# A change to a kernel

A Trainium2 kernel in Tile. Each change is traced through the code before it is run; then its result is given, and at the end why.

## The inputs

From the reference program:

~~~python
D_MODEL = 1024
BATCH = 1
SEQ = 128
DEPTH = 2
DEC_BATCH = 1
DEC_SEQ = 1024
PAST_LEN = 128
GRID_W = 64
N_MIXERS = 2
N_A = (DEPTH + 1) // 2
N_B = DEPTH // 2
HG_HEADS = 8
HG_DK = D_MODEL // HG_HEADS
HG_DV = D_MODEL // HG_HEADS
SCAN_CHUNK = 64
MIX_CHUNK = 128
ROWS_PER_CHUNK = MIX_CHUNK // GRID_W
CM_GROUPS = 8
CM_GROUP_W = D_MODEL // CM_GROUPS
D_FF = 4 * D_MODEL
N_MOD = 6
EPS = 1e-6
kernel_name = "hybrid_hgrn2_chunkmlp_diffusion_step"
_first_inputs = setup_inputs
_narrow_inputs = setup_inputs
~~~

The reference program's inputs, by name, type and shape:

~~~text
x_prompt: float32 [1, 128, 1024]
x_sample: float32 [1, 1024, 1024]
state_hgrn: float32 [1, 1, 2, 8, 128, 128]
c: float32 [1, 1024]
c_ctx: float32 [1024]
ada_w: float32 [2, 1024, 6144]
ada_b: float32 [2, 6144]
norm_mix_g: float32 [2, 1024]
norm_mlp_g: float32 [2, 1024]
mlp_w1: float32 [2, 1024, 4096]
mlp_w2: float32 [2, 4096, 1024]
hgrn_w_in: float32 [1, 1024, 5120]
hgrn_lb_logits: float32 [2, 2, 1024]
hgrn_onorm_g: float32 [1, 8, 128]
hgrn_w_out: float32 [1, 1024, 1024]
cm_w_in: float32 [1, 1024, 2048]
cm_ln_g: float32 [1, 1024]
cm_ln_b: float32 [1, 1024]
cm_w_s: float32 [1, 8, 128, 128]
cm_b_s: float32 [1, 8, 128]
cm_w_out: float32 [1, 1024, 1024]
final_norm_g: float32 [1024]
~~~

## The kernel

This version passes the check below.

~~~python
from contextlib import ExitStack
import concourse.bass as bass
import concourse.tile as tile
from concourse import mybir
from concourse._compat import with_exitstack
F32 = mybir.dt.float32
F32R = mybir.dt.float32r
U8 = mybir.dt.uint8
AF = mybir.ActivationFunctionType
ALU = mybir.AluOpType
PSUM = bass.MemoryType.PSUM
EPS = 1e-6
T = 1152
NC = 9
TB = 384
NTB = 3
KD = 8
V_NORM_MIX = 0
V_NORM_MLP = 16
V_FINAL = 32
V_LN_G = 40
V_LN_B = 48
V_ONORM = 56
V_LOGIT = 64
V_COND = 96
V_ADA_B = 112
V_COLS = 208
def cut(t, off, dims):
    a = t[:]
    return bass.AP(a.tensor, a.offset + off, [list(a.ap[0])] + [list(d) for d in dims])
@with_exitstack
def kernel_body(
    ctx: ExitStack,
    tc: tile.TileContext,
    xT: bass.AP,
    vecs: bass.AP,
    state: bass.AP,
    ada_w: bass.AP,
    w_in: bass.AP,
    w_out: bass.AP,
    w1: bass.AP,
    w2: bass.AP,
    cw_u: bass.AP,
    cw_v: bass.AP,
    cw_out: bass.AP,
    w_s: bass.AP,
    b_s: bass.AP,
    ident: bass.AP,
    sel: bass.AP,
    masks: bass.AP,
    yT: bass.AP,
    new_state: bass.AP,
):
    nc = tc.nc
    const = ctx.enter_context(tc.tile_pool(name="const", bufs=1))
    big = ctx.enter_context(tc.tile_pool(name="big", bufs=1))
    wpool = ctx.enter_context(tc.tile_pool(name="wpool", bufs=2))
    scr = ctx.enter_context(tc.tile_pool(name="scr", bufs=4))
    psum = ctx.enter_context(tc.tile_pool(name="psum", bufs=4, space=PSUM))
    vec_sb = const.tile([128, V_COLS], F32, name="vec_sb")
    nc.sync.dma_start(out=vec_sb, in_=vecs)
    id_sb = const.tile([128, 128], F32, name="id_sb")
    sel_sb = const.tile([128, 2], F32, name="sel_sb")
    mask_sb = const.tile([128, 7, 128], U8, name="mask_sb")
    ones_d = const.tile([128, 128], F32, name="ones_d")
    ones_h = const.tile([128, 128], F32, name="ones_h")
    eps_sb = const.tile([128, 1], F32, name="eps_sb")
    sc32 = const.tile([128, KD, 32], F32, name="sc32")
    sgc = const.tile([128, KD, 2], F32, name="sgc")
    mod = const.tile([128, 2, 48, 2], F32, name="mod")
    amod = const.tile([128, 4, KD, 2], F32, name="amod")
    lb = const.tile([128, 16], F32, name="lb")
    oml = const.tile([128, 16], F32, name="oml")
    lbm = const.tile([128, 16], F32, name="lbm")
    nc.vector.memset(ones_d, 1.0 / 1024.0)
    nc.vector.memset(ones_h, 1.0 / 128.0)
    nc.vector.memset(eps_sb, EPS)
    nc.vector.memset(sc32, 0.0)
    conds = vec_sb[:, V_COND:V_COND + 16].rearrange("p (k c) -> p k c", c=2)
    nc.scalar.activation(sgc, conds, AF.Sigmoid)
    nc.vector.tensor_tensor(out=sc32[:, :, 0:2], in0=conds, in1=sgc, op=ALU.mult)
    xtiles = {}
    def alloc_x():
        for k in range(KD):
            t = big.tile([128, T], F32, tag="X", name=f"x{k}", bufs=KD)
            xtiles[k] = t
    def ptile(name):
        return big.tile([128, TB], F32R, tag="P", name=name, bufs=48)
    def stile(name, n=TB):
        return scr.tile([128, n], F32, tag="s", name=name)
    def zps(name):
        return psum.tile([128, TB], F32, tag="z", name=name)
    def gps(name):
        return psum.tile([128, TB], F32, tag="g", name=name, bufs=3)
    def ranges(j):
        return [(0, 128, 0), (128, TB, 1)] if j == 0 else [(0, TB, 1)]
    def tbs(j):
        return slice(j * TB, (j + 1) * TB)
    specs = []
    for h in range(8):
        for sect in (3, 0, 1, 2, 4) if h == 0 else (4, 3, 0, 1, 2):
            specs.append((w_in[sect * 8 + h], [KD, 128], nc.gpsimd))
    for part in range(2):
        for p in range(4):
            specs.append((w_out[part, p], [2, 4, 128], nc.vector if part == 0 else nc.gpsimd))
    def mlp_specs(l):
        for b in range(8):
            for n in range(4):
                specs.append((w1[l, 4 * b + n], [KD, 128], nc.gpsimd if b == 0 else nc.vector))
            for p in range(4):
                specs.append((w2[l, b, p], [2, 4, 128], nc.gpsimd if b == 7 else nc.vector))
    mlp_specs(0)
    for half in range(2):
        for kp in range(4):
            specs.append((cw_v[half, kp], [2, 512], nc.gpsimd if half == 0 else nc.vector))
    for g in range(8):
        specs.append((cw_u[g], [KD, 128], nc.vector))
    for n in range(8):
        specs.append((cw_out[n], [KD, 128], nc.vector if n < 4 else nc.gpsimd))
    mlp_specs(1)
    wextra = []
    wrot = [0]
    raws = {}
    whl = {}
    wstate = {"load": 0, "split": 0, "use": 0}
    def w_load():
        i = wstate["load"]
        if i >= len(specs):
            return
        src, shape, _ = specs[i]
        raw = wpool.tile([128] + shape, F32, tag="raw", name="wraw", bufs=2)
        nc.sync.dma_start(out=raw, in_=src)
        raws[i] = raw
        wstate["load"] += 1
    def w_split():
        i = wstate["split"]
        if i >= len(specs):
            return
        if wstate["load"] <= i:
            w_load()
        _, shape, eng = specs[i]
        if wextra:
            wrot[0] = (wrot[0] + 1) % 5
            pool, sfx = (wextra[0], "x") if wrot[0] < 3 else (wpool, "")
        else:
            pool, sfx = wpool, ""
        raw = raws.pop(i)
        hi = pool.tile([128] + shape, F32R, tag="wh" + sfx, name="whi")
        lo = pool.tile([128] + shape, F32R, tag="wl" + sfx, name="wlo")
        nc.scalar.activation(hi, raw, AF.Copy)
        eng.tensor_tensor(out=lo, in0=raw, in1=hi.bitcast(F32), op=ALU.subtract)
        whl[i] = (hi, lo)
        wstate["split"] += 1
        w_load()
    def w_next():
        i = wstate["use"]
        wstate["use"] += 1
        while wstate["split"] <= i:
            w_split()
        return whl.pop(i)
    def w_ahead(depth=None):
        d = depth if depth is not None else (4 if wextra else 1)
        n = 0
        while wstate["split"] < wstate["use"] + d and n < 2:
            w_split()
            n += 1
    def mm3(ps, wh, wl, act, n):
        for k in range(n):
            ah, al = act(k)
            nc.tensor.matmul(ps, wh(k), ah, start=(k == 0), stop=False)
            nc.tensor.matmul(ps, wh(k), al, start=False, stop=False)
            nc.tensor.matmul(ps, wl(k), ah, start=False, stop=(k == n - 1))
    def mm_k(ps, w, act):
        mm3(ps, lambda k: w[0][:, k, :], lambda k: w[1][:, k, :], act, KD)
    def mm_p(ps, w, n2, act):
        mm3(ps, lambda k: w[0][:, n2, k, :], lambda k: w[1][:, n2, k, :], act, 4)
    def split(dst_h, dst_l, src, eng):
        nc.scalar.activation(dst_h, src, AF.Copy)
        eng.tensor_tensor(out=dst_l, in0=src, in1=dst_h.bitcast(F32), op=ALU.subtract)
    def ada_load(l, s, kp):
        raw = wpool.tile([128, 2, 512], F32, tag="raw", name="adar", bufs=2)
        nc.sync.dma_start(out=raw, in_=ada_w[l, s, kp])
        return raw
    def ada_gen(slabs):
        todo = [(l, s, kp) for l, s in slabs for kp in range(4)]
        raw = ada_load(*todo[0])
        ps = None
        for i, (l, s, kp) in enumerate(todo):
            yield
            if kp == 0:
                ps = psum.tile([128, 512], F32, tag="n", name="adaps", bufs=1)
            for k2 in range(2):
                kk = 2 * kp + k2
                g = kk % 4
                nc.tensor.matmul(ps[32 * g:32 * g + 32, :], sc32[:, kk, :], raw[:, k2, :],
                                 start=(kk < 4), stop=(kk >= 4))
            if i + 1 < len(todo):
                raw = ada_load(*todo[i + 1])
            if kp == 3:
                sbs = []
                for hf in range(2):
                    sb = stile("adas", 256)
                    nc.scalar.activation(sb, ps[:, hf * 256:(hf + 1) * 256], AF.Copy)
                    sbs.append(sb)
                yield
                pt = psum.tile([128, 4, 2], F32, tag="n", name="adapt", bufs=1)
                for q in range(4):
                    nc.tensor.matmul(pt[:, q, :], sbs[q // 2][:, (q % 2) * 128:(q % 2 + 1) * 128], sel_sb,
                                     start=True, stop=True)
                c0 = V_ADA_B + 48 * l + 4 * s
                nc.vector.tensor_tensor(out=mod[:, l, 4 * s:4 * s + 4, :], in0=pt,
                                        in1=vec_sb[:, c0:c0 + 4].unsqueeze(2).to_broadcast([128, 4, 2]), op=ALU.add)
    def make_a(i):
        l, sub = divmod(i, 2)
        sc = mod[:, l, 24 * sub + 8:24 * sub + 16, :]
        g0 = (V_NORM_MIX if sub == 0 else V_NORM_MLP) + 8 * l
        g = vec_sb[:, g0:g0 + 8].unsqueeze(2).to_broadcast([128, 8, 2])
        nc.vector.scalar_tensor_tensor(out=amod[:, i], in0=sc, scalar=1.0, in1=g, op0=ALU.add, op1=ALU.mult)
    accs = {}
    def sq_step(j, k):
        xs = xtiles[k][:, tbs(j)]
        if k == 0:
            acc = scr.tile([128, TB], F32, tag="acc", name="acc", bufs=1)
            nc.scalar.activation(acc, xs, AF.Square)
            accs[j] = acc
        else:
            sq = stile("sq")
            nc.scalar.activation(sq, xs, AF.Square)
            nc.gpsimd.tensor_tensor(out=accs[j], in0=accs[j], in1=sq, op=ALU.add)
    rstds = {}
    def rms_fin(j):
        ss = psum.tile([128, TB], F32, tag="n", name="ss", bufs=1)
        nc.tensor.matmul(ss, ones_d, accs.pop(j), start=True, stop=True)
        r = scr.tile([128, TB], F32, tag="rstd", name="rstd", bufs=1)
        nc.scalar.activation(r, ss, AF.Sqrt, bias=eps_sb[:, 0:1])
        nc.vector.reciprocal(r, r)
        rstds[j] = r
    H = {}
    def norm_k(i, j, k):
        l, sub = divmod(i, 2)
        r = rstds[j]
        t = stile("nt")
        hh = ptile("hh")
        hl = ptile("hl")
        for a, b, c in ranges(j):
            sl = slice(j * TB + a, j * TB + b)
            av = amod[:, i, k, c:c + 1]
            bv = mod[:, l, 24 * sub + k, c:c + 1]
            nc.vector.scalar_tensor_tensor(out=t[:, a:b], in0=xtiles[k][:, sl], scalar=av, in1=r[:, a:b],
                                           op0=ALU.mult, op1=ALU.mult)
            nc.scalar.activation(hh[:, a:b], t[:, a:b], AF.Identity, bias=bv)
            nc.vector.scalar_tensor_tensor(out=hl[:, a:b], in0=t[:, a:b], scalar=bv,
                                           in1=hh[:, a:b].bitcast(F32), op0=ALU.add, op1=ALU.subtract)
        H[k, j] = (hh, hl)
    def norm_gen(i, j):
        rms_fin(j)
        yield
        for k in range(KD):
            norm_k(i, j, k)
            yield
    def drain(g):
        for _ in g:
            pass
    def step(g):
        next(g, None)
    def hact(j):
        return lambda k: H[k, j]
    def resid(l, m, n, j, ps):
        for a, b, c in ranges(j):
            xs = xtiles[n][:, j * TB + a:j * TB + b]
            g = mod[:, l, 8 * m + n, c:c + 1]
            nc.vector.scalar_tensor_tensor(out=xs, in0=ps[:, a:b], scalar=g, in1=xs, op0=ALU.mult, op1=ALU.add)
    def idle():
        return iter(())
    def first_groups(body, pend):
        ws = [w_next()]
        for j in range(NTB):
            for i in range(3):
                if j == 0 and i > 0:
                    ws.append(w_next())
                body(i, ws[i], j)
                if j == 2:
                    w_ahead()
                step(pend)
                step(pend)
                if j == 1 and i == 2:
                    drain(pend)
    def tail_groups(bodies, make_norm, per_step):
        pend = idle()
        for j in range(NTB):
            for n, body in enumerate(bodies):
                step(pend)
                body(j)
                for _ in range(per_step if n else per_step - 1):
                    step(pend)
                if j == NTB - 1:
                    w_ahead()
            drain(pend)
            pend = make_norm(j)
        return pend
    with tc.manual_schedule():
        alloc_x()
        for j in range(NTB):
            for k in range(KD):
                nc.sync.dma_start(out=xtiles[k][:, tbs(j)], in_=xT[k, :, tbs(j)])
        nc.sync.dma_start(out=sel_sb, in_=sel)
        ada = ada_gen([(0, 2), (0, 3), (0, 0), (0, 1)])
        for k in range(KD):
            sq_step(0, k)
        for _ in ada:
            pass
        make_a(0)
        w_load()
        w_split()
        nc.sync.dma_start(out=id_sb, in_=ident)
        for lev in range(7):
            mk = stile("mk", 128)
            nc.sync.dma_start(out=mk, in_=masks[:, lev, :])
            nc.vector.tensor_copy(mask_sb[:, lev, :], mk)
        l0 = vec_sb[:, V_LOGIT:V_LOGIT + 16]
        l1 = vec_sb[:, V_LOGIT + 16:V_LOGIT + 32]
        nc.vector.tensor_tensor(out=lbm, in0=l0, in1=l1, op=ALU.max)
        nc.vector.tensor_tensor(out=lb, in0=l0, in1=lbm, op=ALU.subtract)
        nc.vector.tensor_tensor(out=oml, in0=l1, in1=lbm, op=ALU.subtract)
        nc.scalar.activation(lb, lb, AF.Exp)
        nc.scalar.activation(oml, oml, AF.Exp)
        nc.vector.tensor_tensor(out=oml, in0=oml, in1=lb, op=ALU.add)
        nc.vector.reciprocal(lbm, oml)
        nc.vector.tensor_tensor(out=lb, in0=lb, in1=lbm, op=ALU.mult)
        nc.vector.tensor_scalar(out=oml, in0=lb, scalar1=-1.0, scalar2=1.0, op0=ALU.mult, op1=ALU.add)
        drain(norm_gen(0, 0))
        def start_norms():
            for j in (1, 2):
                for k in range(KD):
                    sq_step(j, k)
                yield
                g = norm_gen(0, j)
                for _ in g:
                    yield
        pend0 = start_norms()
        OG = {}
        ogt = {}
        with tc.tile_pool(name="gla", bufs=1, reuse_waits="tile") as gla:
            def z_groups(h):
                st = {}
                def silu(dst):
                    def f(j, ps):
                        s = stile("sig")
                        nc.scalar.activation(s, ps, AF.Sigmoid)
                        nc.vector.tensor_tensor(out=dst[:, tbs(j)], in0=ps, in1=s, op=ALU.mult)
                    return f
                def vtok(vt):
                    def f(j, ps):
                        s = stile("vT")
                        nc.scalar.activation(s, ps, AF.Copy)
                        return lambda: vtr(vt, j, s)
                    return f
                def vtr(vt, j, s):
                    tp = gps("vtp")
                    for c in range(3):
                        nc.tensor.transpose(tp[:, c * 128:(c + 1) * 128], s[:, c * 128:(c + 1) * 128], id_sb)
                    nc.scalar.activation(vt[:, 3 * j:3 * j + 3, :], tp.rearrange("p (c v) -> p c v", v=128), AF.Copy)
                def gate(F, d):
                    def f(j, ps):
                        Fs = F[:, d, tbs(j)]
                        nc.scalar.activation(Fs, ps, AF.Sigmoid)
                        nc.gpsimd.tensor_scalar(out=Fs, in0=Fs, scalar1=oml[:, 8 * d + h:8 * d + h + 1],
                                                scalar2=lb[:, 8 * d + h:8 * d + h + 1], op0=ALU.mult, op1=ALU.add)
                    return f
                evs = {}
                def begin(sect):
                    w = w_next()
                    if sect == 4:
                        og = big.tile([128, T], F32, tag="X", name=f"og{h}", bufs=KD)
                        ogt[h] = og
                        st["og"] = og
                        ev = silu(og)
                    elif sect == 3:
                        st["v"] = gla.tile([128, NC, 128], F32, tag="vtok", name="vtok", bufs=2)
                        ev = vtok(st["v"])
                    elif sect == 0:
                        st["q"] = gla.tile([128, T], F32, tag="q", name="q")
                        ev = silu(st["q"])
                    else:
                        if sect == 1:
                            st["F"] = gla.tile([128, 2, T], F32, tag="F", name="F")
                        ev = gate(st["F"], sect - 1)
                    evs[sect] = (w, ev)
                if h == 0:
                    seq = [(3, 0), (0, 0), (3, 1), (0, 1), (3, 2), (0, 2)]
                    seq += [(sect, j) for sect in (1, 2, 4) for j in range(NTB)]
                else:
                    seq = [(sect, j) for sect in (4, 3, 0, 1, 2) for j in range(NTB)]
                post = None
                for sect, j in seq:
                    if sect not in evs:
                        begin(sect)
                    w, ev = evs[sect]
                    ps = zps("zps")
                    mm_k(ps, w, hact(j))
                    if post:
                        post()
                    post = ev(j, ps)
                    if (j == 0 and h + j + (sect in (1, 2, 4)) > 0) or (h == 0 and sect == 3 and j == 2):
                        w_ahead()
                    yield st
                if post:
                    post()
            order = [(0, 0), (1, 2), (0, 1), (1, 1), (0, 2), (1, 0)]
            def gla_gen(h, st):
                q, F, vt, og = st["q"], st["F"], st["v"], st["og"]
                K = gla.tile([128, 2, T], F32, tag="K", name="K")
                Q = gla.tile([128, 2, T], F32, tag="Q", name="Q")
                A = gla.tile([128, NC, 128], F32, tag="A", name="A")
                TT = gla.tile([128, T + T // 2], F32, tag="TT", name="TT")
                for j in range(NTB):
                    nc.gpsimd.tensor_scalar(out=K[:, :, tbs(j)], in0=F[:, :, tbs(j)], scalar1=-1.0, scalar2=1.0,
                                            op0=ALU.mult, op1=ALU.add)
                ks = gla.tile([128, T], F32, tag="km", name="ks", bufs=2)
                nc.vector.tensor_tensor(out=ks, in0=K[:, 0, :], in1=K[:, 1, :], op=ALU.add)
                nc.vector.tensor_tensor(out=Q[:, 0, :], in0=q, in1=F[:, 1, :], op=ALU.mult)
                nc.vector.tensor_tensor(out=Q[:, 1, :], in0=q, in1=F[:, 0, :], op=ALU.mult)
                def kmix(hh):
                    return cut(K, 0, [[2 * hh, T // (2 * hh)], [T + hh, 2], [1, hh]])
                def kview(km, hh):
                    return km.rearrange("p (b two i) -> p b two i", two=2, i=hh)
                km = gla.tile([128, T], F32, tag="km", name="km", bufs=2)
                nc.scalar.activation(kview(km, 1), kmix(1), AF.Copy)
                yield
                yield
                for j in range(NTB):
                    ps = gps("aps")
                    for c in range(3):
                        t0 = (3 * j + c) * 128
                        nc.tensor.matmul(ps[:, c * 128:(c + 1) * 128], ks[:, t0:t0 + 128], q[:, t0:t0 + 128],
                                         start=True, stop=True)
                    nc.scalar.activation(A[:, 3 * j:3 * j + 3, :], ps.rearrange("p (c t) -> p c t", t=128), AF.Copy)
                yield
                Tcur, t0c = F, 0
                hh = 1
                for lev in range(7):
                    nb = T // (2 * hh)
                    n = T // hh
                    Tn, t0n = TT, (0 if lev % 2 == 0 else T)
                    pss = []
                    for j in range(NTB):
                        ps = gps("lps")
                        pss.append(ps)
                        for c in range(3):
                            t0 = (3 * j + c) * 128
                            qm = cut(Q, t0, [[2 * hh, 64 // hh], [T + hh, 2], [1, hh]])
                            nc.tensor.matmul(ps[:, c * 128:(c + 1) * 128], km[:, t0:t0 + 128], qm,
                                             start=True, stop=True)
                    nc.gpsimd.tensor_tensor(out=cut(Tn, t0n, [[1, n]]), in0=cut(Tcur, t0c, [[2, n]]),
                                            in1=cut(Tcur, t0c + 1, [[2, n]]), op=ALU.mult)
                    nc.vector.tensor_tensor(out=kmix(hh), in0=kview(km, hh),
                                            in1=cut(Tcur, t0c + 1, [[2, nb], [n - 1, 2], [0, hh]]), op=ALU.mult)
                    if lev < 6:
                        km = gla.tile([128, T], F32, tag="km", name="km", bufs=2)
                        nc.scalar.activation(kview(km, 2 * hh), kmix(2 * hh), AF.Copy)
                    q0 = cut(Q, 0, [[2 * hh, nb], [1, hh]])
                    q1 = cut(Q, T + hh, [[2 * hh, nb], [1, hh]])
                    nc.vector.tensor_tensor(out=q0, in0=q0, in1=cut(Tcur, t0c + n + 1, [[2, nb], [0, hh]]), op=ALU.mult)
                    nc.vector.tensor_tensor(out=q1, in0=q1, in1=cut(Tcur, t0c, [[2, nb], [0, hh]]), op=ALU.mult)
                    for j in range(NTB):
                        nc.vector.copy_predicated(A[:, 3 * j:3 * j + 3, :],
                                                  mask_sb[:, lev:lev + 1, :].to_broadcast([128, 3, 128]),
                                                  pss[j].rearrange("p (c t) -> p c t", t=128))
                    Tcur, t0c = Tn, t0n
                    hh *= 2
                    yield
                S = []
                for d in range(2):
                    Sd = gla.tile([128, 8, 128], F32, tag="km", name=f"S{d}", bufs=2)
                    S.append(Sd)
                    nc.sync.dma_start(out=Sd[:, 0 if d == 0 else 7, :], in_=state[d, h])
                for part in range(2):
                    for d, j in order[3 * part:3 * part + 3]:
                        tp = gps("ktp")
                        for c in range(3):
                            t0 = (3 * j + c) * 128
                            nc.tensor.transpose(tp[:, c * 128:(c + 1) * 128], K[:, d, t0:t0 + 128], id_sb)
                        nc.scalar.activation(K[:, d, tbs(j)], tp, AF.Copy)
                    yield
                for part in range(2):
                    for d, j in order[3 * part:3 * part + 3]:
                        ups = gps("ups")
                        cs = [3 * j + c for c in range(3)]
                        cs = [c for c in cs[::-1] if c != 1] if d == 1 else [c for c in cs if c != 8]
                        for c in cs:
                            nc.tensor.matmul(ups[:, (c % 3) * 128:(c % 3 + 1) * 128], K[:, d, c * 128:(c + 1) * 128],
                                             vt[:, c, :], start=True, stop=True)
                        for c in cs:
                            u = ups[:, (c % 3) * 128:(c % 3 + 1) * 128]
                            if c == 0:
                                so = stile("so", 128)
                                nc.scalar.activation(so, u, AF.Copy)
                                nc.sync.dma_start(out=new_state[d, h], in_=so)
                                continue
                            i0 = c - 1
                            i1 = i0 + 1 if d == 0 else i0 - 1
                            dc = TT[:, 9 * d + c:9 * d + c + 1]
                            nc.vector.scalar_tensor_tensor(out=S[d][:, i1, :], in0=S[d][:, i0, :], scalar=dc, in1=u,
                                                           op0=ALU.mult, op1=ALU.add)
                    yield
                osqs = {}
                def o_part(j):
                    ops = gps("ops")
                    for c in range(3):
                        ci = 3 * j + c
                        o = ops[:, c * 128:(c + 1) * 128]
                        tk = slice(ci * 128, (ci + 1) * 128)
                        nc.tensor.matmul(o, vt[:, ci, :], A[:, ci, :], start=True, stop=(ci == 0))
                        if ci > 0:
                            nc.tensor.matmul(o, S[0][:, ci - 1, :], Q[:, 1, tk], start=False, stop=False)
                            nc.tensor.matmul(o, S[1][:, ci - 1, :], Q[:, 0, tk], start=False, stop=True)
                    ogs = og[:, tbs(j)]
                    osq = stile("osq")
                    nc.scalar.activation(osq, ops, AF.Square)
                    nc.vector.scalar_tensor_tensor(out=ogs, in0=ops, scalar=vec_sb[:, V_ONORM + h:V_ONORM + h + 1],
                                                   in1=ogs, op0=ALU.mult, op1=ALU.mult)
                    osqs[j] = osq
                def o_norm(j):
                    ogs = og[:, tbs(j)]
                    ss = gps("oss")
                    nc.tensor.matmul(ss, ones_h, osqs[j], start=True, stop=True)
                    r = stile("orstd")
                    nc.scalar.activation(r, ss, AF.Sqrt, bias=eps_sb[:, 0:1])
                    nc.vector.reciprocal(r, r)
                    nc.vector.tensor_tensor(out=ogs, in0=ogs, in1=r, op=ALU.mult)
                o_part(0)
                o_part(1)
                yield
                o_norm(0)
                o_part(2)
                o_norm(1)
                o_norm(2)
                yield
            def split_og(h, j):
                oh = ptile("oh")
                ol = ptile("ol")
                split(oh, ol, ogt[h][:, tbs(j)], nc.gpsimd)
                OG[h, j] = (oh, ol)
            def out_group(part, w, np_, n2, j):
                ps = zps("wops")
                mm_p(ps, w, n2, lambda k: OG[4 * part + k, j])
                resid(0, 2, 2 * np_ + n2, j, ps)
            ada = ada_gen([(0, s) for s in range(4, 12)])
            cur = idle()
            prev = idle()
            slot = 0
            for h in range(8):
                for st in z_groups(h):
                    step(prev)
                    step(cur)
                    if slot % 3 == 1:
                        step(ada)
                    if h == 0:
                        for _ in range(5):
                            step(pend0)
                    slot += 1
                drain(prev)
                prev, cur = cur, gla_gen(h, st)
                step(cur)
            drain(ada)
            make_a(1)
            for j in range(NTB):
                for h in range(4):
                    split_og(h, j)
            alloc_x()
            for k in range(4):
                nc.sync.dma_start(out=xtiles[k], in_=xT[k])
            for np_ in range(3):
                w = w_next()
                for n2 in range(2):
                    for j in range(NTB):
                        out_group(0, w, np_, n2, j)
                        if j == 0 and n2 == 0:
                            w_ahead()
                        step(prev)
                        step(cur)
                        if np_ == 1 and n2 == 0:
                            for h in range(4, 7):
                                split_og(h, j)
                            if j == 2:
                                for k in range(4, 7):
                                    nc.sync.dma_start(out=xtiles[k], in_=xT[k])
            drain(prev)
            drain(cur)
            for j in range(NTB):
                split_og(7, j)
            nc.sync.dma_start(out=xtiles[7], in_=xT[7])
        rest = ctx.enter_context(tc.tile_pool(name="rest", bufs=3, reuse_waits="tile"))
        wextra.append(rest)
        w = w_next()
        for n2 in range(2):
            for j in range(NTB):
                out_group(0, w, 3, n2, j)
                w_ahead()
        ws = {}
        def wo_body(np_, n2):
            def f(j):
                if np_ not in ws:
                    ws[np_] = w_next()
                out_group(1, ws[np_], np_, n2, j)
                sq_step(j, 2 * np_ + n2)
            return f
        pend = tail_groups([wo_body(p, n2) for p in range(4) for n2 in range(2)], lambda j: norm_gen(1, j), 2)
        def mlp(l, pend, make_norm, yp, ada):
            hid = {}
            def a_body(n, w, j):
                ps = zps("aps1")
                mm_k(ps, w, hact(j))
                rl = stile("rl")
                nc.scalar.activation(rl, ps, AF.Relu)
                sq = stile("sqh")
                nc.scalar.activation(sq, rl, AF.Square)
                hh = yp.tile([128, TB], F32R, tag="Y", name="hidh")
                hl = yp.tile([128, TB], F32R, tag="Y", name="hidl")
                split(hh, hl, sq, nc.vector)
                hid[n % 4, j] = (hh, hl)
            def b_body(w, np_, n2, j):
                ps = zps("bps")
                mm_p(ps, w, n2, lambda k: hid[k, j])
                resid(l, 5, 2 * np_ + n2, j, ps)
            for blk in range(8):
                if blk == 0:
                    first_groups(a_body, pend)
                    todo = [3]
                else:
                    todo = range(4 * blk, 4 * blk + 4)
                for n in todo:
                    w = w_next()
                    for j in range(NTB):
                        a_body(n, w, j)
                        if j == 0:
                            w_ahead()
                        step(ada)
                if blk < 7:
                    for np_ in range(4):
                        w = w_next()
                        for n2 in range(2):
                            for j in range(NTB):
                                b_body(w, np_, n2, j)
                                if j == 0 and n2 == 0:
                                    w_ahead()
                        step(ada)
                else:
                    ws = {}
                    def t_body(np_, n2):
                        def f(j):
                            if np_ not in ws:
                                ws[np_] = w_next()
                            b_body(ws[np_], np_, n2, j)
                            sq_step(j, 2 * np_ + n2)
                        return f
                    drain(ada)
                    if l == 0:
                        make_a(2)
                        make_a(3)
                    return tail_groups([t_body(p, n2) for p in range(4) for n2 in range(2)], make_norm, 2)
        with tc.tile_pool(name="y0", bufs=24, reuse_waits="tile") as yp:
            pend = mlp(0, pend, lambda j: norm_gen(2, j), yp, ada_gen([(1, s) for s in range(12)]))
        def gmlp(gm, pend):
            v = gm.tile([128, NC, 1024], F32, name="v")
            for half in range(2):
                ws = [w_next()]
                for c in range(NC):
                    j, o = divmod(c, 3)
                    ps = psum.tile([128, 512], F32, tag="z", name="vps")
                    for k in range(KD):
                        if len(ws) <= k // 2:
                            ws.append(w_next())
                        wh, wl = ws[k // 2]
                        ah = H[k, j][0][:, o * 128:(o + 1) * 128]
                        al = H[k, j][1][:, o * 128:(o + 1) * 128]
                        nc.tensor.matmul(ps, ah, wh[:, k % 2, :], start=(k == 0), stop=False)
                        nc.tensor.matmul(ps, ah, wl[:, k % 2, :], start=False, stop=False)
                        nc.tensor.matmul(ps, al, wh[:, k % 2, :], start=False, stop=(k == KD - 1))
                    nc.scalar.activation(v[:, c, half * 512:(half + 1) * 512], ps, AF.Gelu_apprx_tanh)
                    if half == 0 and c < 6:
                        step(pend)
                        step(pend)
                        if c == 5:
                            drain(pend)
                    if c >= 1:
                        w_ahead(1)
                    if half == 1 and o == 2:
                        ln(gm, v, j)
            return v
        def ln(gm, v, j):
            mv = gm.tile([128, 3, 2], F32, tag="mv", name="mv", bufs=1)
            for i in range(3):
                bs = gm.tile([128, 2, 6], F32, tag="bs", name="bs", bufs=1)
                for q in range(2):
                    nc.vector.bn_stats(out=bs[:, q, :], in_=v[:, 3 * j + i, q * 512:(q + 1) * 512])
                nc.vector.bn_aggr(out=mv[:, i, :], in_=bs)
            rs = gm.tile([128, 3], F32, tag="lnr", name="lnr", bufs=1)
            nc.scalar.activation(rs, mv[:, :, 1], AF.Sqrt, bias=eps_sb[:, 0:1])
            nc.vector.reciprocal(rs, rs)
            for i in range(3):
                vc = v[:, 3 * j + i, :]
                nc.vector.tensor_scalar(out=vc, in0=vc, scalar1=mv[:, i, 0:1], scalar2=rs[:, i:i + 1],
                                        op0=ALU.subtract, op1=ALU.mult)
        def gmlp2(gm, v):
            US = {}
            c3 = "p (c t) -> p c t"
            def spatial(g, j, u, wsg, bias):
                sp = gps("sps")
                for c in range(3):
                    nc.tensor.matmul(sp[:, c * 128:(c + 1) * 128], v[:, 3 * j + c, g * 128:(g + 1) * 128], wsg,
                                     start=True, stop=True)
                s = stile("s")
                nc.vector.scalar_tensor_tensor(out=s.rearrange(c3, t=128), in0=sp.rearrange(c3, t=128),
                                               scalar=vec_sb[:, V_LN_G + g:V_LN_G + g + 1],
                                               in1=bias.unsqueeze(1).to_broadcast([128, 3, 128]),
                                               op0=ALU.mult, op1=ALU.add)
                us = v[:, 3 * j:3 * j + 3, g * 128:(g + 1) * 128]
                nc.vector.tensor_tensor(out=us, in0=s.rearrange(c3, t=128), in1=u.rearrange(c3, t=128), op=ALU.mult)
            def us_split(g, j):
                uh = ptile("uh")
                ul = ptile("ul")
                src = v[:, 3 * j:3 * j + 3, g * 128:(g + 1) * 128]
                nc.scalar.activation(uh.rearrange(c3, t=128), src, AF.Copy)
                eng = nc.gpsimd if g % 4 == 3 else nc.vector
                eng.tensor_tensor(out=ul.rearrange(c3, t=128), in0=src, in1=uh.bitcast(F32).rearrange(c3, t=128),
                                  op=ALU.subtract)
                US[g, j] = (uh, ul)
            for g in range(8):
                w = w_next()
                wsg = gm.tile([128, 128], F32, tag="wsg", name="wsg", bufs=1)
                nc.sync.dma_start(out=wsg, in_=w_s[g])
                bsg = gm.tile([128, 128], F32, tag="bsg", name="bsg", bufs=1)
                nc.sync.dma_start(out=bsg, in_=b_s[g:g + 1, :].to_broadcast([128, 128]))
                bias = bsg
                for j in range(NTB):
                    ps = zps("ups")
                    mm_k(ps, w, hact(j))
                    u = stile("u")
                    nc.scalar.activation(u, ps, AF.Gelu_apprx_tanh)
                    if j == 0:
                        w_ahead()
                        rps = psum.tile([128, 128], F32, tag="g", name="rowsum", bufs=3)
                        nc.tensor.matmul(rps, ones_h, wsg, start=True, stop=True)
                        nc.vector.scalar_tensor_tensor(out=bias, in0=rps, scalar=lnb[:, g:g + 1],
                                                       in1=bsg, op0=ALU.mult, op1=ALU.add)
                    spatial(g, j, u, wsg, bias)
                    if g == 7:
                        for gg in range(8):
                            us_split(gg, j)
            def o_body(n, w, j):
                ps = zps("cops")
                mm_k(ps, w, lambda k: US[k, j])
                resid(1, 2, n, j, ps)
            for n in range(5):
                w = w_next()
                for j in range(NTB):
                    o_body(n, w, j)
                    if j == 0:
                        w_ahead()
                    if j == 1:
                        sq_step(0, n)
            ws = {}
            def t_body(i):
                def f(j):
                    if i not in ws:
                        ws[i] = w_next()
                    o_body(5 + i, ws[i], j)
                    if j > 0:
                        for k in ((0, 1), (2, 3), (4,))[i]:
                            sq_step(j, k)
                    sq_step(j, 5 + i)
                return f
            return tail_groups([t_body(i) for i in range(3)], lambda j: norm_gen(3, j), 3)
        lnb = const.tile([128, KD], F32, name="lnb")
        nc.vector.tensor_scalar(out=lnb, in0=vec_sb[:, V_LN_B:V_LN_B + 8], scalar1=128.0, scalar2=None, op0=ALU.mult)
        with tc.tile_pool(name="gm", bufs=1, reuse_waits="tile") as gm:
            v = gmlp(gm, pend)
            pend = gmlp2(gm, v)
        def final_gen(j):
            rms_fin(j)
            yield
            r = rstds[j]
            for k in range(KD):
                y = stile("y")
                nc.vector.scalar_tensor_tensor(out=y, in0=xtiles[k][:, tbs(j)],
                                               scalar=vec_sb[:, V_FINAL + k:V_FINAL + k + 1], in1=r,
                                               op0=ALU.mult, op1=ALU.mult)
                nc.sync.dma_start(out=yT[k, :, tbs(j)], in_=y)
                yield
        with tc.tile_pool(name="y1", bufs=24, reuse_waits="tile") as yp:
            drain(mlp(1, pend, final_gen, yp, idle()))
def _layout(i):
    import numpy as np
    def f(a):
        return np.ascontiguousarray(a)
    def cols(a):
        return a.reshape(-1, 128).T
    out = {}
    x = np.concatenate([i["x_prompt"][0], i["x_sample"][0]], axis=0)
    out["xT"] = f(x.T.reshape(KD, 128, T))
    cond = np.stack([cols(i["c_ctx"]), cols(i["c"][0])], axis=2).reshape(128, 16)
    out["vecs"] = f(np.concatenate([
        cols(i["norm_mix_g"]), cols(i["norm_mlp_g"]), cols(i["final_norm_g"]),
        cols(i["cm_ln_g"][0]), cols(i["cm_ln_b"][0]), cols(i["hgrn_onorm_g"][0]),
        cols(i["hgrn_lb_logits"]), cond, cols(i["ada_b"])], axis=1))
    out["state"] = f(i["state_hgrn"][0, 0])
    out["ada_w"] = f(i["ada_w"].reshape(2, 4, 2, 128, 12, 512).transpose(0, 4, 1, 3, 2, 5))
    out["w_in"] = f(i["hgrn_w_in"][0].reshape(8, 128, 40, 128).transpose(2, 1, 0, 3))
    out["w_out"] = f(i["hgrn_w_out"][0].reshape(2, 4, 128, 4, 2, 128).transpose(0, 3, 2, 4, 1, 5))
    out["w1"] = f(i["mlp_w1"].reshape(2, 8, 128, 32, 128).transpose(0, 3, 2, 1, 4))
    out["w2"] = f(i["mlp_w2"].reshape(2, 8, 4, 128, 4, 2, 128).transpose(0, 1, 4, 3, 5, 2, 6))
    cw = i["cm_w_in"][0]
    out["cw_u"] = f(cw[:, :1024].reshape(8, 128, 8, 128).transpose(2, 1, 0, 3))
    out["cw_v"] = f(cw[:, 1024:].reshape(4, 2, 128, 2, 512).transpose(3, 0, 2, 1, 4))
    out["cw_out"] = f(i["cm_w_out"][0].reshape(8, 128, 8, 128).transpose(2, 1, 0, 3))
    out["w_s"] = f(i["cm_w_s"][0].transpose(0, 2, 1))
    out["b_s"] = f(i["cm_b_s"][0])
    out["ident"] = np.eye(128, dtype=np.float32)
    sel = np.zeros((128, 2), np.float32)
    sel[0::32, 0] = 1.0
    sel[1::32, 1] = 1.0
    out["sel"] = sel
    s = np.arange(128)[:, None, None]
    t = np.arange(128)[None, None, :]
    h = (1 << np.arange(7))[None, :, None]
    out["masks"] = f(((s // (2 * h) == t // (2 * h)) & (s // h != t // h)).astype(np.float32))
    return out
_OUTS = [("yT", (KD, 128, T)), ("new_state", (2, 8, 128, 128))]
def kernel(**inputs):
    import numpy as np
    import concourse.bacc as bacc
    from concourse.bass_utils import run_bass_kernel_spmd
    nc = bacc.Bacc("TRN2", target_bir_lowering=False, num_devices=1)
    arrays = _layout({k: np.asarray(v) for k, v in inputs.items()})
    args = [nc.dram_tensor(n, a.shape, mybir.dt.from_np(a.dtype), kind="ExternalInput").ap() for n, a in arrays.items()]
    for n, shape in _OUTS:
        args.append(nc.dram_tensor(n, shape, F32, kind="ExternalOutput").ap())
    with tile.TileContext(nc) as tc:
        kernel_body(tc, *args)
    r = run_bass_kernel_spmd(nc, [arrays], core_ids=[0]).results[0]
    y = np.ascontiguousarray(r["yT"].reshape(1024, T).T)
    return y[:128].reshape(1, 128, 1024), y[128:].reshape(1, 1024, 1024), r["new_state"].reshape(1, 1, 2, 8, 128, 128)
~~~

## The check

Each version is built for the chip and then run in the instruction-level simulator with its race detector on. The run must end, and the outputs must be finite and agree with the reference within bounds. A version can fail by a data race, a semaphore race, a deadlock, NaN or inf, wrong values, a read of memory that it has not written, or a refusal by the build. The simulator fills memory that was never written with NaN and refuses most reads of bytes that still belong to an earlier tile. Tile gives a tile its slot at its first write; tiles of one tag take their slots in the order in which the code first writes them, while other ready work may be reordered; a deadlock over slots is found when the kernel is built.

## Change 1, to the kernel above

~~~diff
--- before.py
+++ after.py
@@ -140,8 +140,8 @@
             w_load()
         _, shape, eng = specs[i]
         if wextra:
-            wrot[0] = (wrot[0] + 1) % 5
-            pool, sfx = (wextra[0], "x") if wrot[0] < 3 else (wpool, "")
+            wrot[0] = (wrot[0] + 1) % 4
+            pool, sfx = (wextra[0], "x") if wrot[0] < 2 else (wpool, "")
         else:
             pool, sfx = wpool, ""
         raw = raws.pop(i)
@@ -159,7 +159,7 @@
             w_split()
         return whl.pop(i)
     def w_ahead(depth=None):
-        d = depth if depth is not None else (4 if wextra else 1)
+        d = depth if depth is not None else (3 if wextra else 1)
         n = 0
         while wstate["split"] < wstate["use"] + d and n < 2:
             w_split()
@@ -177,25 +177,29 @@
     def split(dst_h, dst_l, src, eng):
         nc.scalar.activation(dst_h, src, AF.Copy)
         eng.tensor_tensor(out=dst_l, in0=src, in1=dst_h.bitcast(F32), op=ALU.subtract)
+    ada_pool = [wpool, "raw", 2]
     def ada_load(l, s, kp):
-        raw = wpool.tile([128, 2, 512], F32, tag="raw", name="adar", bufs=2)
+        pool, tag, bufs = ada_pool
+        raw = pool.tile([128, 2, 512], F32, tag=tag, name="adar", bufs=bufs)
         nc.sync.dma_start(out=raw, in_=ada_w[l, s, kp])
         return raw
-    def ada_gen(slabs):
+    def ada_gen(slabs, depth=1, tag="n"):
         todo = [(l, s, kp) for l, s in slabs for kp in range(4)]
-        raw = ada_load(*todo[0])
+        bufs = 1 if tag == "n" else 4
+        ahead = [ada_load(*t) for t in todo[:depth]]
         ps = None
         for i, (l, s, kp) in enumerate(todo):
             yield
             if kp == 0:
-                ps = psum.tile([128, 512], F32, tag="n", name="adaps", bufs=1)
+                ps = psum.tile([128, 512], F32, tag=tag, name="adaps", bufs=bufs)
+            raw = ahead.pop(0)
             for k2 in range(2):
                 kk = 2 * kp + k2
                 g = kk % 4
                 nc.tensor.matmul(ps[32 * g:32 * g + 32, :], sc32[:, kk, :], raw[:, k2, :],
                                  start=(kk < 4), stop=(kk >= 4))
-            if i + 1 < len(todo):
-                raw = ada_load(*todo[i + 1])
+            if i + depth < len(todo):
+                ahead.append(ada_load(*todo[i + depth]))
             if kp == 3:
                 sbs = []
                 for hf in range(2):
@@ -203,7 +207,7 @@
                     nc.scalar.activation(sb, ps[:, hf * 256:(hf + 1) * 256], AF.Copy)
                     sbs.append(sb)
                 yield
-                pt = psum.tile([128, 4, 2], F32, tag="n", name="adapt", bufs=1)
+                pt = psum.tile([128, 4, 2], F32, tag=tag, name="adapt", bufs=bufs)
                 for q in range(4):
                     nc.tensor.matmul(pt[:, q, :], sbs[q // 2][:, (q % 2) * 128:(q % 2 + 1) * 128], sel_sb,
                                      start=True, stop=True)
@@ -270,6 +274,17 @@
             xs = xtiles[n][:, j * TB + a:j * TB + b]
             g = mod[:, l, 8 * m + n, c:c + 1]
             nc.vector.scalar_tensor_tensor(out=xs, in0=ps[:, a:b], scalar=g, in1=xs, op0=ALU.mult, op1=ALU.add)
+    def qstep(queue):
+        while queue:
+            try:
+                next(queue[0])
+                return True
+            except StopIteration:
+                queue.pop(0)
+        return False
+    def qdrain(queue):
+        while qstep(queue):
+            pass
     def idle():
         return iter(())
     def first_groups(body, pend):
@@ -278,39 +293,50 @@
             for i in range(3):
                 if j == 0 and i > 0:
                     ws.append(w_next())
+                if i == 0 and j < 2:
+                    while len(pend) > 2 - j:
+                        qstep(pend)
                 body(i, ws[i], j)
                 if j == 2:
                     w_ahead()
-                step(pend)
-                step(pend)
+                for _ in range(3):
+                    qstep(pend)
                 if j == 1 and i == 2:
-                    drain(pend)
-    def tail_groups(bodies, make_norm, per_step):
-        pend = idle()
+                    qdrain(pend)
+    def tail_groups(bodies, make_norm, per_step, lag):
+        queue = []
         for j in range(NTB):
             for n, body in enumerate(bodies):
-                step(pend)
+                if j and n == lag:
+                    queue.append(make_norm(j - 1))
                 body(j)
-                for _ in range(per_step if n else per_step - 1):
-                    step(pend)
+                for _ in range(per_step):
+                    qstep(queue)
                 if j == NTB - 1:
                     w_ahead()
-            drain(pend)
-            pend = make_norm(j)
-        return pend
+        queue.append(make_norm(NTB - 1))
+        return queue
     with tc.manual_schedule():
         alloc_x()
-        for j in range(NTB):
+        for k in range(KD):
+            nc.sync.dma_start(out=xtiles[k][:, tbs(0)], in_=xT[k, :, tbs(0)])
+        nc.sync.dma_start(out=sel_sb, in_=sel)
+        with tc.tile_pool(name="start", bufs=14, reuse_waits="tile") as sp:
+            ada_pool[:] = [sp, "ada", 14]
+            ada = ada_gen([(0, 2), (0, 3), (0, 0), (0, 1)], depth=14, tag="z")
+            step(ada)
             for k in range(KD):
-                nc.sync.dma_start(out=xtiles[k][:, tbs(j)], in_=xT[k, :, tbs(j)])
-        nc.sync.dma_start(out=sel_sb, in_=sel)
-        ada = ada_gen([(0, 2), (0, 3), (0, 0), (0, 1)])
-        for k in range(KD):
-            sq_step(0, k)
-        for _ in ada:
-            pass
+                sq_step(0, k)
+            rms_fin(0)
+            for _ in range(2):
+                step(ada)
+            w_load()
+            for j in (1, 2):
+                for k in range(KD):
+                    nc.sync.dma_start(out=xtiles[k][:, tbs(j)], in_=xT[k, :, tbs(j)])
+            drain(ada)
+            ada_pool[:] = [wpool, "raw", 2]
         make_a(0)
-        w_load()
         w_split()
         nc.sync.dma_start(out=id_sb, in_=ident)
         for lev in range(7):
@@ -328,7 +354,8 @@
         nc.vector.reciprocal(lbm, oml)
         nc.vector.tensor_tensor(out=lb, in0=lb, in1=lbm, op=ALU.mult)
         nc.vector.tensor_scalar(out=oml, in0=lb, scalar1=-1.0, scalar2=1.0, op0=ALU.mult, op1=ALU.add)
-        drain(norm_gen(0, 0))
+        for k in range(KD):
+            norm_k(0, 0, k)
         def start_norms():
             for j in (1, 2):
                 for k in range(KD):
@@ -590,7 +617,7 @@
             for j in range(NTB):
                 split_og(7, j)
             nc.sync.dma_start(out=xtiles[7], in_=xT[7])
-        rest = ctx.enter_context(tc.tile_pool(name="rest", bufs=3, reuse_waits="tile"))
+        rest = ctx.enter_context(tc.tile_pool(name="rest", bufs=2, reuse_waits="tile"))
         wextra.append(rest)
         w = w_next()
         for n2 in range(2):
@@ -605,7 +632,7 @@
                 out_group(1, ws[np_], np_, n2, j)
                 sq_step(j, 2 * np_ + n2)
             return f
-        pend = tail_groups([wo_body(p, n2) for p in range(4) for n2 in range(2)], lambda j: norm_gen(1, j), 2)
+        pend = tail_groups([wo_body(p, n2) for p in range(4) for n2 in range(2)], lambda j: norm_gen(1, j), 1, 3)
         def mlp(l, pend, make_norm, yp, ada):
             hid = {}
             def a_body(n, w, j):
@@ -658,11 +685,15 @@
                     if l == 0:
                         make_a(2)
                         make_a(3)
-                    return tail_groups([t_body(p, n2) for p in range(4) for n2 in range(2)], make_norm, 2)
+                    return tail_groups([t_body(p, n2) for p in range(4) for n2 in range(2)], make_norm, 1, 3)
         with tc.tile_pool(name="y0", bufs=24, reuse_waits="tile") as yp:
-            pend = mlp(0, pend, lambda j: norm_gen(2, j), yp, ada_gen([(1, s) for s in range(12)]))
+            with tc.tile_pool(name="adap", bufs=2, reuse_waits="tile") as ap:
+                ada_pool[:] = [ap, "ada", 2]
+                pend = mlp(0, pend, lambda j: norm_gen(2, j), yp, ada_gen([(1, s) for s in range(12)], depth=2))
         def gmlp(gm, pend):
             v = gm.tile([128, NC, 1024], F32, name="v")
+            while len(pend) > 2:
+                qstep(pend)
             for half in range(2):
                 ws = [w_next()]
                 for c in range(NC):
@@ -677,14 +708,17 @@
                         nc.tensor.matmul(ps, ah, wh[:, k % 2, :], start=(k == 0), stop=False)
                         nc.tensor.matmul(ps, ah, wl[:, k % 2, :], start=False, stop=False)
                         nc.tensor.matmul(ps, al, wh[:, k % 2, :], start=False, stop=(k == KD - 1))
+                        if c == NC - 1 and k % 2 == 1 and k < KD - 1:
+                            w_split()
                     nc.scalar.activation(v[:, c, half * 512:(half + 1) * 512], ps, AF.Gelu_apprx_tanh)
                     if half == 0 and c < 6:
-                        step(pend)
-                        step(pend)
+                        for _ in range(4):
+                            qstep(pend)
+                        if c == 2:
+                            while len(pend) > 1:
+                                qstep(pend)
                         if c == 5:
-                            drain(pend)
-                    if c >= 1:
-                        w_ahead(1)
+                            qdrain(pend)
                     if half == 1 and o == 2:
                         ln(gm, v, j)
             return v
@@ -771,7 +805,7 @@
                             sq_step(j, k)
                     sq_step(j, 5 + i)
                 return f
-            return tail_groups([t_body(i) for i in range(3)], lambda j: norm_gen(3, j), 3)
+            return tail_groups([t_body(i) for i in range(3)], lambda j: norm_gen(3, j), 2, 1)
         lnb = const.tile([128, KD], F32, name="lnb")
         nc.vector.tensor_scalar(out=lnb, in0=vec_sb[:, V_LN_B:V_LN_B + 8], scalar1=128.0, scalar2=None, op0=ALU.mult)
         with tc.tile_pool(name="gm", bufs=1, reuse_waits="tile") as gm:
@@ -789,7 +823,7 @@
                 nc.sync.dma_start(out=yT[k, :, tbs(j)], in_=y)
                 yield
         with tc.tile_pool(name="y1", bufs=24, reuse_waits="tile") as yp:
-            drain(mlp(1, pend, final_gen, yp, idle()))
+            qdrain(mlp(1, pend, final_gen, yp, idle()))
 def _layout(i):
     import numpy as np
     def f(a):
~~~

### Trace

1. Hunks in order.
 - `w_split`: rotation modulo 4, two trips to `rest` ("whx"/"wlx"), two to `wpool`; `w_ahead` default depth 3.
 - `ada_load`/`ada_gen`: pool, tag and depth are variable; PSUM tag "n" or "z".
 - `qstep`/`qdrain`: a list of generators replaces a single one.
 - `first_groups` and `tail_groups`: norms are queued, with `lag`.
 - Start: pool "start" (14 x 4 KiB), x loads split, `rms_fin(0)` and `w_load` earlier, `norm_k` called directly.
 - `rest` bufs 3 to 2; new pool "adap" (2 x 4 KiB) inside "y0".
 - `gmlp`: queue handling, `w_split()` inside the last chunk, `w_ahead(1)` removed.
 - The tails take (1, 3) or (2, 1); the final call is `qdrain`.

2. Space in bytes per partition, small tiles padded to 32.
 - const 5664: vec 832, id 512, sel 32, mask 896, ones 1024, eps 32, sc32 1024, sgc 64, mod 768, amod 256, lb group 192, lnb 32.
 - big: X 36864, P 73728. wpool 24576. scr 6144+1536+1536 = 9216. Base sum 150048.
 - With start (57344): 207392. With unchanged gla (62208): 212256.
 - With rest 16384, y0 36864, adap 8192: 211488. With rest and gm (38016): 204448.
 - The Trainium skill's SBUF page leaves about 208 KiB = 212992, so every phase fits; the old gm phase needed 212640. PSUM is z 4 + g 3 + n 1 = 8 banks, unchanged.

3. Start. The first `step(ada)` makes 14 loads and stops before item 0. `rms_fin(0)` takes "n", now free of ada, after the eight `sq_step(0, k)`. Two more steps run items 0 and 1 and load items 14 and 15 into slots 0 and 1, after the matmuls that release them have been issued. `drain(ada)` follows with no further load, since i+14 reaches 16. `ada_pool` is restored before the gla ada generator, whose body starts lazily. A "z" adaps of [128, 512] is one bank, like the existing "vps". `w_load` sets load to 1, so `w_split` uses raw 0. `norm_k(0,0,k)` reads `rstds[0]`, set earlier, and mod slabs 2, 3, 0, 1, all drained. x columns for j=1,2 are loaded before `start_norms` reads them.

4. Weight slots. After `wextra.append(rest)` the rotation goes 1(x), 2(w), 3(w), 0(x): four slots, each reused by the fourth weight after it. The np=3 weight of part 0 sits in wpool. The first `w_ahead` takes x0 and the free wpool slot; the next split takes the current weight's own slot, so ACT waits until PE finishes the remaining groups. PE and `resid` on VectorE need nothing from ACT there, and lo is on GpSimd, so PE moves on. The old version also split into slots whose last reader came later in the code (five slots, four held in a tail, two splits after body 0).

5. Tail of part 1, j=2. Splits e, f after body 0 reuse weights a, b (last read in bodies 1, 3); g after body 1 reuses c (body 5). All are waits on PE matmuls.

6. acc has `bufs=1`. Does lag 3 lock up? At j=1, `sq_step(1,0)` writes a new acc before `rms_fin(0)` is issued (after body 3). ACT waits; PE runs bodies 1 to 3, their banks freed by `resid` on VectorE, which needs no ACT result. Then the `ss` matmul reads acc0 and frees it. No cycle.

7. j=2 is tighter. norm 0 needs nine steps: five at j=1 (n=3..7), three at j=2 n=0..2, the ninth at n=3. `rms_fin(1)` comes after body 4. ACT stands at Square(acc2); `hh` of the norm step after body 0 is behind it; `hl` on VectorE waits for `hh`, so resid 1 waits. PE needs banks for bodies 1, 2, 3, 4: exactly four z slots, body 0's being released by resid 0, issued before that `hl`. PE reaches the `ss` matmul, "n" is free after sqrt 0, and acc1 depends only on j=1 work. ACT then resumes. Body 5 needs resid 1, which precedes anything needing g. It closes under in-order queues, and reordering only loosens it.

8. The other tails. mlp has the same counts; the splits ahead of gmlp are cw_v half 0 on GpSimd, and mlp(1) has none left. In gmlp2 (lag 1, two steps) `rms_fin(0)` follows body 1 at j=1; six norm steps are done by j=2 n=0, eight at n=1, the ninth plus `rms_fin(1)` at n=2. PE needs only two banks meanwhile. `final_gen`'s y tiles share "s" with the blocked squares and may stall VectorE at body 1, after resid 1; bodies 2 to 4 still fit.

9. rstd, `bufs=1`: the queue is serial, so `rms_fin(j+1)` is issued after all eight `norm_k` of j. `accs.pop(j)` is keyed by j, so no value is swapped.

10. H before use. Tails return [norm 1, norm 2], norm 0 being popped. `first_groups`: `len(pend) > 2 - j` at j=1 forces norm 1 to its end; `qdrain` at j=1, i=2 finishes norm 2 before j=2. `gmlp`: c=2 drops to length 1 before c=3, and c=5 drains before c=6. P has 48 slots: in part 1, 24 OG tiles of part 0 are already free and eight more go per j; in gmlp2, US of j=0 frees 16 before norm 0. `H` is not read inside any tail (OG, hid, US are).

11. gmlp weights. Four are held per half. At c=8, `w_split()` after k=1, 3, 5 reuses slots whose last reads have just been issued; the fourth comes on demand at half 1, c=0, k=6. After half 1 the same splits fetch cw_u, and depth 3 in the g loop keeps current plus three = 4 slots. In `first_groups` the j=2 splits use the free slot and then weights just finished.

12. ada in mlp(0): depth 2 with two slots; item i+2 loads after item i's matmuls. Tag "n" is not shared mid-slab: pend is drained in `first_groups` before the first `step(ada)`, and `drain(ada)` precedes the tail. `adap` closes after that.

13. Forecast: a pass. The riskiest access is Square into the single acc slot before the previous `rms_fin`; it closes because `resid` for body 0 precedes the blocked `hl` and four z banks carry PE to the `ss` matmul. A deadlock there is the remaining risk.

Verdict before the run: it passes the check (chance of passing: 81 in 100).

### Result

The version passed the check.

## Why change 1 passed

A near version deadlocked:

~~~text
DeadlockException: Deadlock detected!
Tile wraw_15131 (needed by I-15132, InstDMACopy from kernel.py::132) is waiting for a slot of tag 'raw' of pool 'wpool' (bufs=2); all of that tag's slots are held by wraw_14814, wraw_14900.
Tile whi_14896 (needed by I-14898, InstActivation from kernel.py::150) is waiting for a slot of tag 'whx' of pool 'rest' (bufs=2); all of that tag's slots are held by whi_14596, whi_14810.
Tile vps_15042 (needed by I-15043, InstMatmult from kernel.py::708) is waiting for a slot of tag 'z' of pool 'psum' (bufs=4); all of that tag's slots are held by vps_14902, vps_14952, vps_14990, vps_15016.
[cut]
~~~

From that version to this one:

~~~diff
--- before.py
+++ after.py
@@ -709,4 +709,6 @@
                         nc.tensor.matmul(ps, ah, wl[:, k % 2, :], start=False, stop=False)
                         nc.tensor.matmul(ps, al, wh[:, k % 2, :], start=False, stop=(k == KD - 1))
+                        if c == NC - 1 and k % 2 == 1 and k < KD - 1:
+                            w_split()
                     nc.scalar.activation(v[:, c, half * 512:(half + 1) * 512], ps, AF.Gelu_apprx_tanh)
                     if half == 0 and c < 6:
@@ -718,6 +720,4 @@
                         if c == 5:
                             qdrain(pend)
-                    if c >= 1:
-                        w_ahead(1)
                     if half == 1 and o == 2:
                         ln(gm, v, j)
~~~

In `gmlp`, every chunk `c` reads all four weights of a half, and `% 4` with `rest` at `bufs=2` leaves exactly four slots. The near version kept `w_ahead(1)` under `if c >= 1:`. After chunk 1, `use` is four ahead of the half's start, so it splits a fifth weight. Its `whi` needs the slot of `ws[0]`, which chunks 2 to 8 still read.

The message fits. `whi_14896` waits for 'whx'; its activation `I-14898` is on ScalarE, whose instructions `tc.manual_schedule()` keeps in code order. The Gelu evacuations come later in code order, so four `vps` tiles, from `vps_14902` to `vps_15016`, hold every 'z' slot. `vps_15042` then waits, and the matmuls that would free the weight never issue. That the four are chunks 2 to 5 is likely; the message names no chunk. `wraw_15131` waits because the raw tiles behind the stuck split are not consumed.

Within `gmlp` the passing version splits ahead only under `if c == NC - 1 and k % 2 == 1 and k < KD - 1:`, directly after the last read of `ws[k // 2]`. Earlier Gelus are already queued, so ScalarE waits only on issued matmuls. The rule comes from the code's slot counts and the message. The older kernel kept `w_ahead(1)` safely because `bufs=3` plus two gave a fifth slot.

The trace in hindsight. Step 11 decides it: "reuses slots whose last reads have just been issued" closes the place where the near version locked up, though it never says what the removed `w_ahead(1)` would do with four slots. The space sums recount: 207392, 212256, 211488 and 204448 bytes, against about 208 KiB. So do the nine steps per `norm_gen`, with `rms_fin(1)` after body 4 in the long tails. Step 13 ranks the single acc slot as the riskiest access; the near run instead points at the weight slots of `gmlp`. The pass settles the acc doubt of steps 6 to 8 for the build and simulator; a chip run is not run.

To carry over. When a change lowers the number of weight slots, recount every prefetch against the weights still being read. Under `tc.manual_schedule()`, a split that needs a held weight's slot and is placed before that weight's last read blocks ScalarE, and deadlocks if the PSUM evacuations those reads need stand behind it.
